# A change to a kernel

A Trainium2 kernel in raw Bass. Each change is traced through the code before it is run; then its result is given, and at the end why.

## The inputs

From the reference program:

~~~python
D_MODEL = 1024
BATCH = 1
SEQ = 512
DEPTH = 2
GRID_W = 64
CTX_LEN = 256
N_MIXERS = 4
GROUP_WIDTH = D_MODEL // N_MIXERS
MIX_WIDTH = N_MIXERS * GROUP_WIDTH
HEAD_DIM = 64
D_FF = 4 * D_MODEL
EPS = 1e-6
NEG_INF = -1e30
ROPE_BASE = 10000.0
DA_HEADS = GROUP_WIDTH // HEAD_DIM
DA_QK_DIM = HEAD_DIM // 2
DA_V_DIM = HEAD_DIM
DA_Q_BLOCK = 128
HG_HEADS = 4
HG_DK = GROUP_WIDTH // HG_HEADS
HG_DV = GROUP_WIDTH // HG_HEADS
HG_CHUNK = 64
NA_HEADS = GROUP_WIDTH // HEAD_DIM
NA_KH = 8
NA_KW = 16
NA_Q_BLOCK_W = 16
NA_BAND_W = 2 * NA_KW
SW_HEADS = GROUP_WIDTH // HEAD_DIM
SW_KV_HEADS = 2
SW_GROUPS = SW_HEADS // SW_KV_HEADS
SW_WINDOW = 128
SW_BLOCK = 128
IN_SIZES = (GROUP_WIDTH, GROUP_WIDTH, GROUP_WIDTH,
            GROUP_WIDTH, GROUP_WIDTH, GROUP_WIDTH, GROUP_WIDTH, GROUP_WIDTH,
            GROUP_WIDTH, GROUP_WIDTH, GROUP_WIDTH,
            SW_HEADS * HEAD_DIM, SW_KV_HEADS * HEAD_DIM, SW_KV_HEADS * HEAD_DIM)
IN_COLS = sum(IN_SIZES)
def setup_inputs(seed: int = 0) -> dict:
    key = jax.random.key(seed)
    ks = jax.random.split(key, 24)
    def nrm(k, shape, s):
        return s * jax.random.normal(k, shape, jnp.float32)
    def gain(k, shape):
        return 1.0 + 0.02 * jax.random.normal(k, shape, jnp.float32)
    L = DEPTH
    return {
        'x': nrm(ks[0], (BATCH, SEQ, D_MODEL), 1.0),
        'c': nrm(ks[1], (BATCH, D_MODEL), 1.0),
        'ctx': nrm(ks[2], (BATCH, CTX_LEN, D_MODEL), 1.0),
        'c_ctx': nrm(ks[3], (D_MODEL,), 1.0),
        'w_mod': nrm(ks[4], (L, D_MODEL, 6 * D_MODEL), 0.5 * D_MODEL ** -0.5),
        'b_mod': nrm(ks[5], (L, 6 * D_MODEL), 0.01),
        'norm1_g': gain(ks[6], (L, D_MODEL)),
        'norm2_g': gain(ks[7], (L, D_MODEL)),
        'w_in': nrm(ks[8], (L, D_MODEL, IN_COLS), D_MODEL ** -0.5),
        'w_out': nrm(ks[9], (L, MIX_WIDTH, D_MODEL), MIX_WIDTH ** -0.5),
        'da_q_gain': gain(ks[10], (L, DA_QK_DIM)),
        'da_k_gain': gain(ks[11], (L, DA_QK_DIM)),
        'da_lambda': nrm(ks[12], (L, 4, DA_QK_DIM), 0.1),
        'da_sub_gain': gain(ks[13], (L, DA_V_DIM)),
        'hg_lb_logits': nrm(ks[14], (L, 2, GROUP_WIDTH), 0.5),
        'hg_out_gain': gain(ks[15], (L, HG_DV)),
        'na_q_gain': gain(ks[16], (L, HEAD_DIM)),
        'na_k_gain': gain(ks[17], (L, HEAD_DIM)),
        'na_rpb': nrm(ks[18], (L, NA_HEADS, 2 * NA_KH - 1, 2 * NA_KW - 1), 0.1),
        'sw_q_gain': gain(ks[19], (L, HEAD_DIM)),
        'sw_k_gain': gain(ks[20], (L, HEAD_DIM)),
        'sw_sink': nrm(ks[21], (L, SW_HEADS), 1.0),
        'w_ff1': nrm(ks[22], (L, D_MODEL, D_FF), D_MODEL ** -0.5),
        'w_ff2': nrm(ks[23], (L, D_FF, D_MODEL), D_FF ** -0.5),
    }
def setup_inputs(seed=0):
    import zlib
    import numpy as np
    out = dict(_drawn_inputs(seed))
    spreads = {}
    factors = {'norm1_g': 8.0,
     'norm2_g': 4.432,
     'da_q_gain': 8.0,
     'da_k_gain': 8.0,
     'da_lambda': 3.409,
     'da_sub_gain': 64.0,
     'hg_out_gain': 8.0,
     'na_q_gain': 8.0,
     'na_k_gain': 8.0,
     'na_rpb': 23.101,
     'sw_q_gain': 8.0,
     'sw_k_gain': 8.0,
     'sw_sink': 8.0}
    for name, (base, spread) in spreads.items():
        noise = np.random.default_rng([zlib.crc32(name.encode()), seed]).standard_normal(out[name].shape)
        drawn = base * np.exp(spread * noise) if base else spread * noise
        out[name] = jnp.asarray(drawn.astype(out[name].dtype))
    for name, factor in factors.items():
        out[name] = (out[name] * factor).astype(out[name].dtype)
    return out
~~~

## The kernel

This version passes the check below. Parts that the changes do not touch are left out, as marked.

~~~python
import math
from contextlib import ExitStack
import numpy as np
import concourse.bass as bass
from concourse import mybir
F32 = mybir.dt.float32
F32R = mybir.dt.float32r
U8 = mybir.dt.uint8
ALU = mybir.AluOpType
ACT = mybir.ActivationFunctionType
AX = mybir.AxisListType
P = 128
D = 1024
KT = D // P
LAT, CTX = 512, 256
T = LAT + CTX
DEPTH = 2
GW = 256
UC = 256
# ... lines 20 to 25 left out
SEGS = ((0, LAT), (LAT, T))
# ... lines 27 to 33 left out
C_SW = 6 * P + 4 * LAT
C_NA = C_SW + 2 * P
C_SGN = C_NA + 96
NCF = C_SGN + 2
# ... lines 38 to 46 left out
    for hd, cp, cc, cs in ((32, C_P32, C_CA, C_SA), (64, C_P64, C_CS, C_SS)):
# ... lines 48 to 76 left out
def chunks_of(u):
    l = u[1]
    lat_only = l == DEPTH - 1
    if u[0] == "mod":
        return ["row", "turn"]
    if u[0] in ("out", "ff1", "ff2"):
        return [(ct, s) for ct in range(2) for s in range(1 if lat_only else 2)]
    if u[2] in ("DAv", "HGi"):
        return [("tok", tt) for tt in range(6)]
    if lat_only and u[2] in ("NAq", "SWq", "DAq", "HGg", "HGq"):
        return [(ct, 0) for ct in range(2)]
    return [(ct, s) for ct in range(2) for s in range(2)]
# ... lines 89 to 135 left out
def build(nc, t):
# ... lines 137 to 178 left out
    with ctx:
# ... lines 180 to 192 left out
        xT, _ = place("xT", [P, KT, T])
        cf, _ = place("cf", [P, NCF])
        cb, _ = place("cb", [P, NCB], U8)
        raw, _ = place("raw", [P, 2, KT, UC])
        whi, _ = place("whi", [P, 2, KT, UC], F32R)
        wlo, _ = place("wlo", [P, 2, KT, UC], F32R)
        pcol, _ = place("pcol", [P, DEPTH, NROWS[0]])
        pcol2, _ = place("pcol2", [P, DEPTH, NROWS2])
        mods, _ = place("mods", [P, DEPTH, 48, 2])
        mrow, _ = place("mrow", [2, UC])
        silu_c, _ = place("silu_c", [P, KT, 2])
        siluw, _ = place("siluw", [P, 16])
        amod, _ = place("amod", [P, KT, 2])
        lamv, _ = place("lamv", [P, DEPTH, 4, 32])
        lamt, _ = place("lamt", [P, 2, 32])
        lams, _ = place("lams", [P, 4])
        nlam, _ = place("nlam", [P, 1])
        sink, _ = place("sink", [P, DEPTH, 4])
        gq, _ = place("gq", [P, 4])
        lbt, _ = place("lbt", [P, 6, 4])
        small, _ = place("small", [P, 32])
        epsc, _ = place("epsc", [P, 1])
        x0 = at[0]
        xhi, _ = place("xhi", [P, KT, T], F32R)
        xlo, _ = place("xlo", [P, KT, T], F32R)
        scratch0 = at[0]
        hhi, e = place("hhi", [P, KT, T], F32R, scratch0)
        hlo, e = place("hlo", [P, KT, T], F32R, e)
        frel, _ = place("frel", [P, 2, LAT], F32, e)
        mix, _ = place("mix", [P, KT, T], F32, scratch0)
# ... lines 223 to 227 left out
        KB = 1024
# ... lines 229 to 233 left out
        bias, _ = place("bias", [P, 3, 4, 256], F32, s0 + 24 * KB)
# ... lines 235 to 239 left out
        phase("NA", s0 + 36 * KB, [("xr", [P, 4, T]), ("vt", [P, 2, T]), ("y", [P, 2, T]), ("v", [P, 9, 256])])
# ... lines 241 to 251 left out
        gp = ctx.enter_context(nc.psum_tensor("gp", [P, 2, 512], F32))
        sp_ = ctx.enter_context(nc.psum_tensor("sp", [P, 4, 512], F32))
        tp = ctx.enter_context(nc.psum_tensor("tp", [P, 512], F32))
        op_ = ctx.enter_context(nc.psum_tensor("op", [P, 512], F32))
# ... lines 256 to 262 left out
        group_done = sem("group_done")
# ... lines 264 to 266 left out
        out_done = sem("out_done")
        S = {}
        counts = {"params2": 16 * (DEPTH * (2 * DEPTH + 2 * 4 + 6 * 2 + 2) + 1)}
        dense_before = {}
        PER_LAYER = {"HG_" + n: c for n, c in dict(
            tot=1, kready=4, interread=4, ke=4, cumdone=4, oms=2, a=42, decay=1, osq=2, fa=4, qexp=4, eg=4, lev=36, levk=36, cleared=1,
            ktcopied=6, kexp=4, dexp=36, oread=6, d=36, kt=6, state=22, orstd=2, aused=42, uread=12, u=12, inter=2,
            lastd=4, lnf=4, qe=4, sc=42, qdup=16 * 8).items()}
        for which in (1, 2):
# ... lines 276 to 282 stand in the diff
                S[key] = sem(key)
            return S[key]
        def upto(l, name, value):
            return ls(l, name), value + l * PER_LAYER.get(name, 0)
        N = lambda u, c: group_no[u, c]
        def wait_used(eng, u):
            eng.wait_ge(group_done, N(u, "row" if u[0] == "mod" else chunks_of(u)[-1]) + 1)
        def wait_read(eng, u, n=None):
            if n is None:
                for n in sorted(N(u, c) for c in chunks_of(u)[-2:]):
# ... lines 293 to 295 left out
        bank = lambda n: gp[:, group_bank[n], :]
        ident = cf[:, C_ID:C_ID + P]
        def jobs_of(m, l):
            jobs = []
            last = l == DEPTH - 1
            if m == "NA":
                for h in range(4):
                    rows = slice(64 * (h % 2), 64 * (h % 2) + 64)
                    q, k = buf("NA", "xr")[rows, h // 2, :], buf("NA", "xr")[rows, 2 + h // 2, :]
                    v = lambda i, h=h: buf("NA", "v")[:, i, 64 * h:64 * h + 64]
                    for cbk in range(4):
                        band = (0, 8, 24, 32)[cbk]
                        jobs.append(dict(q=[q[:, P * cbk:P * cbk + P]], segs=[(0, 256, [k[:, 8 * band:8 * band + 256]], 0),
                                                                              (256, 256, [k[:, LAT:T]], 256)],
                                         bias=(0, 256, bias[:, (0, 1, 1, 2)[cbk], h, :]), rest=(256, 256, 256), n=512,
                                         v=[v(i) for i in ((0, 1), (4, 5), (5, 6), (2, 3))[cbk]] + [v(7), v(8)],
                                         head=h, out=("grid", cbk), rows=rows))
                    for qt in range(0 if last else 2):
                        c = LAT + P * qt
                        jobs.append(dict(q=[q[:, c:c + P]], segs=[(0, 256, [k[:, LAT:T]], 0)], bias=None,
                                         rest=(0, 256, 0), n=256, v=[v(7), v(8)], head=h, out=("plain", c), rows=rows))
            if m == "SW":
                for h in range(4):
# ... lines 319 to 322 left out
                    for n in range(4):
# ... lines 324 to 326 left out
                        if n > 0:
                            masks.append((0, cf[:, C_SW:C_SW + P]))
                        if n < 3:
                            masks.append((w - P, cf[:, C_SW + P:C_SW + 2 * P]))
# ... lines 331 to 356 left out
        MIXT = {"DA": 0, "HG": 2, "NA": 4, "SW": 6}
        JOBS = {(m, l): jobs_of(m, l) for m in ("NA", "SW", "DA") for l in range(DEPTH)}
# ... lines 359 to 363 left out
        def probs(m, n, mp=0):
            if m == "DA":
                return buf("DA", "p")[:, n % 2, mp, :]
            return buf("NAp" if m == "NA" else "SW", "p")[:, n % 2, :]
        def probs_t(m, n):
            return buf("NAp" if m == "NA" else m, "pt")[:, n % 2, :]
        def tiles_of(m):
            if m == "NA":
                return [("NAq", 0, 0), ("NAq", 1, 1), ("NAk", 0, 2), ("NAk", 1, 3)]
            if m == "SW":
                return [("SWq", 0, 0), ("SWq", 1, 1), ("SWkv", 0, 2)]
            return [("DAq", 0, 0), ("DAq", 1, 1), ("DAk", 0, 2), ("DAk", 1, 3)]
        GAIN = {"NAq": 0, "SWq": 1, "DAq": 2}
        AVG = {"NA": C_B64, "SW": C_B64, "DA": C_B32}
        ROPE = {"SW": (C_P64, C_CS, C_SS), "DA": (C_P32, C_CA, C_SA)}
        for m in ("NA", "SW", "DA"):
# ... lines 380 to 382 left out
            PER_LAYER.update({m + "_" + n: c for n, c in dict(
                sq=nt0, copied=nt0, ms=nt0, rstd=nt0, scaled=nt0, rot=nt0, rotread=nt0, ready=1, s=scored, max=scored,
                exp=scored, sfree=len(jobs0), p=len(jobs0), o=len(jobs0), oread=len(jobs0), pt=turned,
                ptcopied=turned).items()})
        PER_LAYER.update(NA_vturn=9, NA_vfree=9, SW_vturn=6, SW_vfree=6, x_final=1, lamdot=1, lamexp=1, silu_done=1)
        def tile_len(l, n):
            return LAT if l == DEPTH - 1 and n[2:] == "q" else T
        def tile_segs(l, n):
            return SEGS[:1] if tile_len(l, n) == LAT else SEGS
# ... lines 392 to 394 left out
        for m, l in JOBS:
            last_prj = {"NA": ("prj", l, "NAv"), "SW": ("prj", l, "NAv"), "DA": ("prj", l, "NAv")}[m]
            dense_before[m, l] = sum(group_bank[n] == 0 for n in range(N(last_prj, chunks_of(last_prj)[-1]) + 1))
        block = ctx.enter_context(nc.Block())
        @block.sync
        def _(sp):
            sp.dma_start(cf[:, :], t["cf"]).then_inc(consts_in, 16)
# ... lines 402 to 406 left out
            def bias_load(l):
                sp.wait_ge(*upto(l, "e2_zero", 1))
                for r in range(8):
                    sp.dma_start(e1[r:r + 1, :, :, :], t["na_rpb"][l:l + 1, :, 7 - r:15 - r, :]).then_inc(ls(l, "rpb_in"), 16)
                sp.wait_ge(*upto(l, "e2_done", 1))
                for v, off in enumerate((0, -8, -16)):
                    for qc in range(16):
                        j0 = off - qc + 15 + 16
                        sp.dma_start(bias[8 * qc:8 * qc + 8, v, :, :],
                                     e2[:, :, j0:j0 + 32, :].rearrange("p h j r -> p h (j r)")).then_inc(ls(l, "bias_in"), 16)
            for i, u in enumerate(units):
                if i >= 2:
                    w = units[i - 2]
                    if w[0] == "mod":
                        wait_used(sp, w)
                    else:
# ... lines 423 to 432 stand in the diff
            sp.wait_ge(out_done, 64)
        @block.gpsimd
        def _(pool):
            nc.gpsimd.memset(epsc[:, :], EPS).then_inc(ls(0, "eps_set"), 1)
            def hgrn(l):
                last = l == DEPTH - 1
                g = lambda name: ls(l, "HG_" + name)
                gupto = lambda name, value: upto(l, "HG_" + name, value)
                q, k_, tmp = buf("HG", "q"), buf("HG", "k"), buf("HG", "tmp")
                kd = buf("HGx", "kd")
                wait_used(pool, ("prj", l, "HGf1"))
# ... lines 444 to 448 left out
                for tt in range(ntile):
                    for j in range(6):
                        B = 1 << j
# ... lines 452 to 466 left out
                    pool.wait_ge(*gupto("qexp", h + 1))
                    nc.gpsimd.tensor_tensor(q[:, h, 0:end], q[:, h, 0:end], tmp[:, h % 2, 0:end], ALU.mult).then_inc(g("qe"), 1)
            def low(s):
                pool.wait_ge(hi_done, s + 1)
                nc.gpsimd.tensor_tensor(wlo[:, s % 2, :, :], raw[:, index[splits[s]] % 2, :, :],
                                        whi[:, s % 2, :, :].bitcast(F32), ALU.subtract).then_inc(lo_done, 1)
            for s, u in enumerate(splits):
                if u[0] == "out" and u[2] == 0:
# ... lines 475 to 480 stand in the diff
            def start_group(n):
                assert n == started[0], "groups in the planned order"
# ... lines 483 to 512 stand in the diff
                if c == "row":
                    if index[u] == 0:
                        pe.wait_ge(*upto(0, "silu_done", 1))
                    pe.wait_ge(landed[index[u] % 2], landed_at[u])
                    for k in range(KT):
                        mm = pe.matmul(bank(n)[0:2, 0:UC], silu_c[:, k, :], raw[:, index[u] % 2, k, :],
                                       start=(k == 0), stop=(k == KT - 1))
                else:
                    wait_read(pe, None, N(u, "row"))
                    for i in range(2):
                        mm = pe.transpose(bank(n)[:, 2 * i:2 * i + 2], mrow[0:2, P * i:P * i + P], cf[0:2, C_ID:C_ID + 2])
                mm.then_inc(group_done, 1)
            def fill(slot):
                for u, c in slot:
                    if u[0] == "mod":
                        modulation(u, c)
                    else:
                        dense(u, c)
            def norm_sums(l, which, ks):
                segs = SEGS[:1] if (which == 2 and l == DEPTH - 1) else SEGS
                for k in ks:
                    pe.wait_ge(*upto(l, f"sq{which}", k + 1))
                    for s, (a, b) in enumerate(segs):
                        mm = pe.matmul(sp_[:, s, 0:b - a], cf[:, C_ONE:C_ONE + P], nsq[:, k % 2, a:b],
                                       start=(k == 0), stop=(k == KT - 1))
                    mm.then_inc(ls(l, f"sq{which}_read" if k < KT - 1 else f"ms{which}"), 1)
            def head_norms(m, l):
                tiles = tiles_of(m)
# ... lines 541 to 548 stand in the diff
                        pe.wait_ge(*upto(l, m + "_scaled", i - 1))
                    for (a, b) in tile_segs(l, tiles[i][0]):
                        mm = pe.matmul(sp_[:, 2 * (i % 2) + (1 if a else 0), 0:b - a], cf[:, AVG[m]:AVG[m] + P],
                                       buf(m, "y")[:, i % 2, a:b], start=True, stop=True)
                    mm.then_inc(ls(l, m + "_ms"), 1)
                def turn(i):
                    if m == "NA":
                        return
                    pe.wait_ge(*upto(l, m + "_scaled", i + 1))
# ... lines 558 to 560 left out
                    pe.matmul((tp, op_)[i % 2][:, :], cf[:, perm:perm + P], buf(m, "xr")[:, tiles[i][2], 0:LAT],
# ... lines 562 to 569 left out
                if m == "NA":
                    u = ("prj", l, "NAv")
                    for c in chunks_of(u):
                        dense(u, c)
                    wait_read(pe, u)
                    for i in range(9):
# ... lines 576 to 578 left out
                        for ct in range(2):
                            mm = pe.transpose((tp, op_)[i % 2][:, P * ct:P * ct + P], buf("NA", "vt")[:, ct, o:o + P], ident)
                        mm.then_inc(ls(l, "NA_vturn"), 1)
                if m == "SW":
                    wait_read(pe, ("prj", l, "SWkv"))
# ... lines 584 to 589 left out
            def attention(m, l):
# ... lines 591 to 595 left out
                def scores(n):
                    j = jobs[n]
                    for mp in range(nm):
# ... lines 599 to 601 left out
                        for (o, w, ks, _) in j["segs"]:
                            mm = pe.matmul(sp_[:, 2 * (unit % 2) + o // 512, o % 512:o % 512 + w], j["q"][mp], ks[mp],
                                           start=True, stop=True)
                        mm.then_inc(ls(l, m + "_s"), 1)
                def turn(n):
# ... lines 607 to 609 left out
                    for i, (k0, k1) in enumerate(pieces(j)):
                        if b + i >= 2:
                            pe.wait_ge(*upto(l, m + "_ptcopied", b + i - 1))
                        for k in range(k0, k1):
                            mm = pe.transpose((tp, op_)[(b + i) % 2][:, P * (k - k0):P * (k - k0) + P], probs(m, n)[:, P * k:P * k + P], ident)
                        mm.then_inc(ls(l, m + "_pt"), 1)
                def weigh(n):
# ... lines 617 to 621 left out
                    for k in range(nk):
                        mm = pe.matmul(gp[j["rows"], 0, 0:P], j["v"][k], probs_t(m, n)[:, P * k:P * k + P],
                                       start=(k == 0), stop=(k == nk - 1))
                    mm.then_inc(ls(l, m + "_o"), 1)
# ... lines 626 to 637 left out
                if m == "DA":
                    for i in range(2):
                        pe.wait_ge(*upto(l, "DA_osq", i + 1))
                        for s, (a, b) in enumerate(SEGS[:1] if l == DEPTH - 1 else SEGS):
                            mm = pe.matmul(sp_[:, 2 * i + s, 0:b - a], cf[:, C_B64:C_B64 + P], buf("DA", "y")[:, i, a:b],
                                           start=True, stop=True)
                        mm.then_inc(ls(l, "DA_oms"), 1)
            def hgrn(l):
# ... lines 646 to 657 left out
                def weigh(tt, j, i):
# ... lines 659 to 661 left out
                    for h in range(4):
                        mm = pe.matmul((tp, op_)[h // 2][64 * (h % 2):64 * (h % 2) + 64, 0:P],
                                       v[:, tt, 64 * h:64 * h + 64], buf("HG", "at")[:, i % 2, h, :],
                                       start=(j == 0), stop=(j == 6))
                    mm.then_inc(g("aused"), 1)
                pend = None
                for tt in range(ntile):
                    for j in range(7):
# ... lines 670 to 674 left out
                        for h in range(4):
# ... lines 676 to 679 left out
                            mm = pe.matmul(sp_[:, idx % 4, P * h:P * h + P], kk, qq, start=True, stop=True)
                        mm.then_inc(g("sc"), 1)
# ... lines 682 to 691 left out
                def keys(i):
# ... lines 693 to 695 left out
                    for h in range(4):
                        mm = pe.transpose((tp, op_)[i % 2][:, P * h:P * h + P], k_[:, h, P * tt:P * tt + P], ident)
                    mm.then_inc(g("kt"), 1)
                pe.wait_ge(*gupto("ke", 4))
                keys(0)
                for i, tt in enumerate(STATE_TILES):
# ... lines 702 to 706 left out
                    for half in range(2):
                        for h in range(4):
                            r = slice(64 * half, 64 * half + 64)
                            mm = pe.matmul(sp_[:, 2 * (i % 2) + half, 64 * h:64 * h + 64], buf("HG", "at")[r, i % 2, h, :],
                                           v[r, tt, 64 * h:64 * h + 64], start=True, stop=True)
                        mm.then_inc(g("u"), 1)
# ... lines 713 to 715 left out
                for s in range(1 if last else 2):
                    if s:
                        pe.wait_ge(*gupto("interread", 2))
                    for c in range(8 * s, 8 if s == 0 else 12):
                        for h in range(4):
                            mm = pe.matmul((tp, op_)[h // 2][64 * (h % 2):64 * (h % 2) + 64, 64 * (c - 8 * s):64 * (c - 8 * s) + 64],
                                           buf("HGx", "s")[:, c, 64 * h:64 * h + 64], q[:, h, 64 * c:64 * c + 64],
                                           start=True, stop=True)
                    mm.then_inc(g("inter"), 1)
                for i in range(2):
                    pe.wait_ge(*gupto("osq", i + 1))
                    for s, (a, b) in enumerate(SEGS[:1] if last else SEGS):
                        mm = pe.matmul(sp_[:, 2 * i + s, 0:b - a], cf[:, C_B64:C_B64 + P], buf("HG", "tmp")[:, i, a:b],
                                       start=True, stop=True)
                    mm.then_inc(g("oms"), 1)
            pe.wait_ge(consts_in, 16)
            pe.wait_ge(params_in, 16 * 5)
            for l in range(DEPTH):
                n = NROWS[l]
                mm = pe.transpose(tp[:, P * l:P * l + n], prow[0:n, l, :], cf[0:n, C_ID:C_ID + n])
            mm.then_inc(ls(0, "pturn"), 1)
            for k in range(KT):
# ... lines 738 to 740 left out
                for s, (a, b) in enumerate(SEGS):
# ... lines 742 to 744 left out
                    for tt in range(a // P, b // P):
                        mm = pe.transpose(sp_[:, i % 4, P * tt - a:P * tt - a + P], xin[:, tt, P * k:P * k + P], ident)
                    mm.then_inc(ls(0, "xt_turned"), 1)
                modulation(("mod", 0, k // 4, k % 4), "turn")
            pe.wait_ge(params2_in, counts["params2"])
            for l in range(DEPTH):
                mm = pe.transpose(op_[:, P * l:P * l + NROWS2], prow2[:, l, :], cf[0:NROWS2, C_ID:C_ID + NROWS2])
            mm.then_inc(ls(0, "pturn2"), 1)
            for l in range(DEPTH):
                last = l == DEPTH - 1
                if l == 0:
                    norm_sums(0, 1, range(KT))
                for m in ("NA", "SW", "DA"):
                    head_norms(m, l)
                    attention(m, l)
# ... lines 760 to 775 stand in the diff
                        for c in chunks_of(u):
                            dense(u, c)
                        if q == 3 and not last and j >= 1:
                            norm_sums(l + 1, 1, (2 * j - 2, 2 * j - 1))
                if not last:
                    norm_sums(l + 1, 1, (KT - 2, KT - 1))
            pe.wait_ge(*upto(DEPTH - 1, "x_final", 1))
            for tt in range(4):
                for half in range(2):
# ... lines 785 to 787 left out
                    for k in range(4):
                        mm = pe.transpose(sp_[:, i % 4, P * k:P * k + P], xT[:, 4 * half + k, P * tt:P * tt + P], ident)
                    mm.then_inc(ls(0, "yt"), 1)
        @block.scalar
        def _(act):
# ... lines 793 to 798 left out
            def after_unit(u):
                while nexts[0] < len(splits):
# ... lines 801 to 808 left out
                    nc.scalar.activation(whi[:, s % 2, :, :], raw[:, index[v] % 2, :, :], ACT.Copy).then_inc(hi_done, 1)
            def fill(slot):
                for u, c in slot:
                    if c == ("row" if u[0] == "mod" else chunks_of(u)[-1]):
                        after_unit(u)
            def norm(l, which):
                segs = SEGS[:1] if (which == 2 and l == DEPTH - 1) else SEGS
                end = segs[-1][1]
                act.wait_ge(*upto(l, f"ms{which}", 1))
                link(nc.scalar.activation(nrs[:, 0:end], sp_[:, 0:2, :].rearrange("p b c -> p (b c)")[:, 0:end],
                                          ACT.Ln, bias=epsc[:, 0:1]))
                nc.scalar.activation(nrs[:, 0:end], nrs[:, 0:end], ACT.Exp, scale=-0.5).then_inc(ls(l, f"rstd{which}"), 1)
                sh = 0 if which == 1 else 3
                for k in range(KT):
                    act.wait_ge(*upto(l, f"nx{which}", k + 1))
                    for s, (a, b) in enumerate(segs):
                        ins = nc.scalar.activation(nt1[:, k % 2, a:b], nt1[:, k % 2, a:b], ACT.Identity,
                                                   bias=mods[:, l, 8 * sh + k, s:s + 1], scale=amod[:, k, s:s + 1])
                    link(ins)
                    nc.scalar.activation(xhi[:, k, 0:end], nt1[:, k % 2, 0:end], ACT.Copy).then_inc(ls(l, f"xhi{which}"), 1)
            def squares(l, which, ks, before=None):
                end = LAT if (which == 2 and l == DEPTH - 1) else T
                for k in ks:
                    if before:
                        for s in range(1 if end == LAT else 2):
                            wait_read(act, None, N(before, (k % 2, s)))
# ... lines 835 to 837 left out
            def head_norms(m, l):
                tiles = tiles_of(m)
                before = {"SW": "NA", "DA": "SW"}.get(m)
                if before:
                    act.wait_ge(*upto(l, before + "_oread", len(JOBS[before, l])))
                    wait_read(act, ("prj", l, {"SW": "SWkv", "DA": "DAv"}[m]))
                def square(i):
                    n, ct, slot = tiles[i]
# ... lines 846 to 848 left out
                    if m == "NA":
# ... lines 850 to 852 left out
                    if m == "NA" and ct == 1:
                        after_unit(("prj", l, n))
# ... lines 855 to 877 left out
            def attention(m, l):
                jobs = JOBS[m, l]
                nm = 2 if m == "DA" else 1
                def expo(n):
                    j = jobs[n]
                    for mp in range(nm):
# ... lines 884 to 894 left out
                        ins = nc.scalar.activation(probs(m, n, mp)[:, 0:j["n"]], src, ACT.Exp,
                                                   bias=small[:, unit % 4:unit % 4 + 1],
# ... lines 897 to 916 left out
                if m == "DA":
                    end = LAT if l == DEPTH - 1 else T
                    act.wait_ge(*upto(l, "DA_oread", len(jobs)))
                    for i in range(2):
                        nc.scalar.activation(buf("DA", "y")[:, i, 0:end], mix[:, i, 0:end], ACT.Square)\
                          .then_inc(ls(l, "DA_osq"), 1)
                    for i in range(2):
                        act.wait_ge(*upto(l, "DA_oms", i + 1))
# ... lines 925 to 927 left out
                        nc.scalar.activation(y, y, ACT.Exp, scale=-0.5).then_inc(ls(l, "DA_orstd"), 1)
            def hgrn(l):
# ... lines 930 to 934 left out
                act.wait_ge(*upto(l, "DA_final", 1))
# ... lines 936 to 941 left out
                for c in chunks_of(u):
                    n = N(u, c)
                    a, b = SEGS[c[1]]
                    act.wait_ge(group_done, n + 1)
# ... lines 946 to 948 left out
                for half in range(2):
                    u = ("prj", l, f"HGf{half}")
                    for c in chunks_of(u):
                        n = N(u, c)
                        a, b = SEGS[c[1]]
                        act.wait_ge(group_done, n + 1)
# ... lines 955 to 971 left out
                for tt in range(ntile):
                    for j in range(6):
                        B = 1 << j
# ... lines 975 to 1053 left out
            for l in range(DEPTH):
# ... lines 1055 to 1071 left out
                for i in (6, 7):
                    k = MIX_ORDER[i]
                    act.wait_ge(*upto(l, "mix_ready", i - 5))
# ... lines 1075 to 1082 left out
                for q in range(4):
                    for j in range(4):
                        u = ("ff1", l, q, j)
                        for c in chunks_of(u):
# ... lines 1087 to 1089 left out
                            act.wait_ge(group_done, n + 1)
# ... lines 1091 to 1111 left out
        def _(dve):
# ... lines 1113 to 1118 left out
            def fill(slot):
                for u, c in slot:
                    n = N(u, c)
                    dve.wait_ge(group_done, n + 1)
# ... lines 1123 to 1142 left out
            def refine(y, ms):
                link(V.scalar_tensor_tensor(out=ms, in0=ms, scalar=EPS, in1=y, op0=ALU.add, op1=ALU.mult))
                link(V.scalar_tensor_tensor(out=ms, in0=ms, scalar=-0.5, in1=y, op0=ALU.mult, op1=ALU.mult))
                return V.scalar_tensor_tensor(out=y, in0=ms, scalar=1.5, in1=y, op0=ALU.add, op1=ALU.mult)
            averages = lambda i, end: sp_[:, 2 * i:2 * i + 2, :].rearrange("p b c -> p (b c)")[:, 0:end]
            def norm(l, which):
                segs = SEGS[:1] if (which == 2 and l == DEPTH - 1) else SEGS
# ... lines 1150 to 1154 left out
                link(V.tensor_scalar(amod[:, :, :], mods[:, l, 8 * sc:8 * sc + 8, :], 1.0, None, ALU.add))
                link(V.tensor_tensor(amod[:, :, :], amod[:, :, :],
                                     pcol[:, l, grow:grow + 8].unsqueeze(2).to_broadcast([P, 8, 2]), ALU.mult))
# ... lines 1158 to 1163 left out
                for k in range(KT):
# ... lines 1165 to 1169 left out
                low(KT - 1)
            def head_norms(m, l):
                tiles = tiles_of(m)
                xr = buf(m, "xr")
                def copy(i):
                    n, ct, slot = tiles[i]
                    if m != "NA":
                        return
                    for s, (a, b) in enumerate(tile_segs(l, n)):
                        g = N(("prj", l, n), (ct, s))
                        dve.wait_ge(group_done, g + 1)
                        out, src = xr[:, slot, a:b], bank(g)[:, 0:b - a]
# ... lines 1182 to 1187 left out
                def scale(i):
                    n, ct, slot = tiles[i]
                    end = tile_len(l, n)
                    gain = gq[:, GAIN[n]:GAIN[n] + 1] if n in GAIN else \
                        pcol2[:, l, {"NAk": G_NAK, "SWkv": G_SWK, "DAk": G_DAK}[n]:][:, 0:1]
# ... lines 1193 to 1198 left out
                def rope(i):
                    if m == "NA":
                        return
                    slot = tiles[i][2]
                    _, cc, cs = ROPE[m]
                    rot = buf(m, "rot")[:, i % 2, :]
                    dve.wait_ge(*upto(l, m + "_rot", i + 1))
                    V.tensor_tensor(rot, (tp, op_)[i % 2][:, :], cf[:, cs:cs + LAT], ALU.mult).then_inc(ls(l, m + "_rotread"), 1)
                    link(V.tensor_tensor(xr[:, slot, 0:LAT], xr[:, slot, 0:LAT], cf[:, cc:cc + LAT], ALU.mult))
                    ins = V.tensor_tensor(xr[:, slot, 0:LAT], xr[:, slot, 0:LAT], rot, ALU.add)
# ... lines 1209 to 1217 left out
                if m == "NA":
                    for ct in range(2):
                        for s, (a, b) in enumerate(SEGS):
                            g = N(("prj", l, "NAv"), (ct, s))
                            dve.wait_ge(group_done, g + 1)
                            out, src = buf("NA", "vt")[:, ct, a:b], bank(g)[:, 0:b - a]
                            if s == 0:
                                out = out.rearrange("p (c r) -> p r c", r=8)
                                src = src.rearrange("p (r c) -> p r c", c=GRID)
                            ins = V.tensor_copy(out, src)
                            ins.then_inc(bank_free[group_bank[g]], 1)
                if m == "NA":
# ... lines 1230 to 1242 stand in the diff
                nm = 2 if m == "DA" else 1
                def maxima(n):
                    j = jobs[n]
                    for mp in range(nm):
                        unit = nm * n + mp
                        c = small[:, unit % 4:unit % 4 + 1]
                        dve.wait_ge(*upto(l, m + "_s", unit + 1))
                        full = sp_[:, 2 * (unit % 2):2 * (unit % 2) + 2, :].rearrange("p b c -> p (b c)")
# ... lines 1251 to 1256 left out
                        if m == "NA":
                            if j["bias"]:
                                V.tensor_tensor(p[:, 0:256], full[:, 0:256], j["bias"][2], ALU.add)
# ... lines 1260 to 1262 left out
                        else:
                            w = j["w"]
                            for o, mask in j["masks"]:
                                V.tensor_tensor(p[:, o:o + P], full[:, o:o + P], mask, ALU.add)
# ... lines 1267 to 1276 left out
                def finish(n):
# ... lines 1278 to 1281 left out
                    if m == "SW":
                        link(V.tensor_tensor(sums, sums, small[:, 8 + u0 % 4:9 + u0 % 4], ALU.add))
                    link(V.reciprocal(sums, sums))
                    p = probs(m, n)[:, 0:j["n"]]
                    if m == "DA":
# ... lines 1287 to 1289 left out
                        V.scalar_tensor_tensor(out=p, in0=probs(m, n, 1)[:, 0:j["n"]], scalar=s1, in1=p,
                                               op0=ALU.mult, op1=ALU.add).then_inc(ls(l, m + "_p"), 1)
# ... lines 1292 to 1318 left out
                if m == "DA":
                    end = LAT if l == DEPTH - 1 else T
                    for i in range(2):
                        dve.wait_ge(*upto(l, "DA_orstd", i + 1))
# ... lines 1323 to 1325 left out
                    ins.then_inc(ls(l, "DA_final"), 1)
            def hgrn(l):
# ... lines 1328 to 1342 left out
                def gates(h):
# ... lines 1344 to 1347 left out
                    for s in range(2):
                        wait_read(dve, None, N(("prj", l, f"HGf{h // 2}"), (h % 2, s)))
                    if l > 0:
                        link(V.tensor_scalar(c, c, lbt[:, 4, h:h + 1], lbt[:, 3, h:h + 1], ALU.mult, ALU.add))
                    V.tensor_scalar(k_[:, h, :], c, -1.0, 1.0, ALU.mult, ALU.add).then_inc(g("kready"), 1)
# ... lines 1353 to 1374 left out
                def products(tt, j, idx):
                    B = 1 << j
# ... lines 1377 to 1387 left out
                def differences(tt, j, idx):
                    B = 1 << j
                    nb = P // (2 * B)
                    ct = cum[:, :, P * tt:P * tt + P].rearrange("p h (n w) -> p h n w", w=2 * B)
# ... lines 1392 to 1454 left out
                for i in range(11):
                    if i in (0, 4, 6):
                        dve.wait_ge(*gupto("uread", {0: 4, 4: 8, 6: 12}[i]))
                    for r, order in ((FW, fw), (BW, bw)):
                        c, d = order[i], order[i + 1]
                        V.tensor_tensor(st[r, d, :].rearrange("p (h v) -> p h v", v=64), st[r, c, :].rearrange("p (h v) -> p h v", v=64),
                                        ref[r, :, 16 + c].unsqueeze(2).to_broadcast([64, 4, 64]), ALU.mult).then_inc(dve_step, 1)
                        steps[0] += 1
                    dve.wait_ge(dve_step, steps[0])
                    for r, order in ((FW, fw), (BW, bw)):
                        c, d = order[i], order[i + 1]
                        V.tensor_tensor(st[r, d, :], st[r, d, :], uu[r, c, :], ALU.add).then_inc(g("state"), 1)
# ... lines 1467 to 1474 left out
                for i in range(2):
# ... lines 1476 to 1480 left out
                    V.tensor_tensor(m, m, gate[:, i, 0:end], ALU.mult).then_inc(ls(l, "mix_ready"), 1)
            def mix_low(l, i):
# ... lines 1483 to 1485 left out
                V.tensor_tensor(xlo[:, k, 0:end], mix[:, k, 0:end], xhi[:, k, 0:end].bitcast(F32), ALU.subtract)\
                 .then_inc(ls(l, "mixsplit"), 1)
            def add_back(u, gate_chunk, l, link_last=False):
                for c in chunks_of(u):
# ... lines 1490 to 1493 left out
                    dve.wait_ge(group_done, n + 1)
# ... lines 1495 to 1524 left out
            V.tensor_tensor(lbt[:, 1:3, :], pcol2[:, 0, R_LB:R_LB + 8].rearrange("p (a b) -> p a b", b=4),
                            lbt[:, 0, :].unsqueeze(1).to_broadcast([P, 2, 4]), ALU.subtract).then_inc(ls(0, "lbdiff"), 1)
            for l in range(DEPTH):
# ... lines 1528 to 1538 left out
                V.tensor_reduce(lams[:, 0:2], lamt[:, :, :], AX.X, ALU.add).then_inc(ls(l, "lamdot"), 1)
# ... lines 1540 to 1547 left out
                V.memset(small[:, 18:19], 0.0).then_inc(ls(l, "e2_zero"), 1)
                norm(l, 1)
                dve.wait_ge(*upto(l, "rpb_in", 16 * 8))
                V.tensor_copy(e2[:, :, 16:47, :], e1[:, :, :, :].rearrange("p h r j -> p h j r")).then_inc(ls(l, "e2_done"), 1)
# ... lines 1552 to 1561 left out
                for q in range(4):
                    for j in range(4):
                        u = ("ff1", l, q, j)
                        for c in chunks_of(u):
# ... lines 1566 to 1568 left out
                            wait_read(dve, None, N(u, c))
# ... lines 1570 to 1585 left out
def program(nc, shapes):
    t = {n: nc.dram_tensor(f"in_{n}", shape, F32, kind="ExternalInput").ap() for n, shape in shapes.items()}
    t["cf"] = nc.dram_tensor("const_f", (P, NCF), F32, kind="ExternalInput").ap()
# ... lines 1589 to 1602 left out
~~~

## The check

Each version is built for the chip and then run in the instruction-level simulator with its race detector on. The run must end, and the outputs must be finite and agree with the reference within bounds. A version can fail by a data race, a semaphore race, a deadlock, NaN or inf, wrong values, a read of memory that it has not written, or a refusal by the build. The simulator fills memory that was never written with NaN and refuses most reads of bytes that still belong to an earlier tile. The race detector takes semaphore waits and drains, with what follows from them, as order. Queue order serves between TensorE's matmuls and transposes, except in the row-tile case below; on another engine it does not order a compute instruction's write after an earlier compute instruction's read, whatever the distance. It also counts as data races, when nothing orders them, two engines on one PSUM bank and 32-partition quadrant, reads included; two matmuls from different row tiles of one tiling mode into one bank and quadrant; and two Pool instructions in which different Q7 cores both read or both write the same 16 partitions, the cores being counted from each operand's start partition. A wait on an engine's compute instruction covers its earlier compute instructions. Most reads of SBUF or PSUM bytes last written under another tensor's name are refused, padding included.

## Change 1, to the kernel above

~~~diff
--- before.py
+++ after.py
@@ -276,7 +276,7 @@
             PER_LAYER.update({f"sq{which}": KT, f"sq{which}_read": KT - 1, f"rstd{which}": 1, f"ms{which}": 1, f"nx{which}": KT,
                               f"xhi{which}": KT, f"xn{which}": KT})
         PER_LAYER.update(h_sq=64, h_hi=64, h_split=64, mixhi=KT, mixsplit=KT, rpb_in=16 * 8, bias_in=16 * 48,
-                         e2_zero=1, e2_done=1, mix_ready=2, DA_final=1, DA_oms=2, DA_orstd=2, DA_osq=2)
+                         e2_zero=1, e2_done=1, mix_ready=2, bias_masked=12, DA_final=1, DA_oms=2, DA_orstd=2, DA_osq=2)
         def ls(l, name):
             key = name if name in PER_LAYER else f"{name}_{l}"
             if key not in S:
@@ -423,10 +423,8 @@
                         sp.wait_ge(lo_done, split_no[w] + 1)
                 for (c, n, s), src in unit_dmas(u):
                     sp.dma_start(raw[:, i % 2, :, c:c + n], src).then_inc(landed[i % 2], 16)
-                if i == 9:
-                    bias_load(0)
-                if u == ("prj", DEPTH - 1, "NAk"):
-                    bias_load(DEPTH - 1)
+                if u[0] == "prj" and u[2] == "SWq":
+                    bias_load(u[1])
             for tt in range(4):
                 sp.wait_ge(*upto(0, "y_copied", 2 * tt + 2))
                 sp.dma_start(t["out"][0, P * tt:P * tt + P, :], xin[:, tt, :]).then_inc(out_done, 16)
@@ -475,6 +473,14 @@
                     hgrn(u[1])
                 if not (u[0] == "out" and u[2] < 2):
                     low(s)
+                if u[0] == "prj" and u[2] == "NAv":
+                    pool.wait_ge(*upto(u[1], "bias_in", 16 * 48))
+                    for v in range(3):
+                        bv = bias[:, v, :, :].rearrange("p h (j r) -> p h j r", r=8)
+                        for h in range(4):
+                            nc.gpsimd.tensor_tensor(bv[:, h], bv[:, h], cf[:, C_NA + 32 * v:C_NA + 32 * v + 32]
+                                                    .unsqueeze(2).to_broadcast([P, 32, 8]), ALU.add)\
+                              .then_inc(ls(u[1], "bias_masked"), 1)
         @block.tensor
         def _(pe):
             started = [0]
@@ -483,30 +489,36 @@
                 started[0] += 1
                 if group_turn[n]:
                     pe.wait_ge(bank_free[group_bank[n]], group_turn[n])
-            def dense(u, c, ready=None):
-                n = N(u, c)
+            def dense(u, *cs, ready=None):
                 s = split_no[u] % 2
-                if c == chunks_of(u)[0]:
+                if cs[0] == chunks_of(u)[0]:
                     pe.wait_ge(lo_done, split_no[u] + 1)
-                start_group(n)
+                for c in cs:
+                    start_group(N(u, c))
                 hi, lo = (hhi, hlo) if u[0] == "ff2" else (xhi, xlo)
                 for i, k in enumerate(MIX_ORDER if u[0] == "out" else range(KT)):
                     if ready:
                         ready(i)
-                    if c[0] == "tok":
-                        a, b = P * c[1], P * c[1] + P
-                        out = bank(n)[:, 0:UC]
-                        trips = ((hi[:, k, a:b], whi[:, s, k, :]), (hi[:, k, a:b], wlo[:, s, k, :]), (lo[:, k, a:b], whi[:, s, k, :]))
-                    else:
-                        ct, (a, b) = c[0], SEGS[c[1]]
-                        out = bank(n)[:, 0:b - a]
-                        w0, w1 = P * ct, P * ct + P
-                        trips = ((whi[:, s, k, w0:w1], hi[:, k, a:b]), (whi[:, s, k, w0:w1], lo[:, k, a:b]),
-                                 (wlo[:, s, k, w0:w1], hi[:, k, a:b]))
-                    for j, (lhs, rhs) in enumerate(trips):
-                        mm = pe.matmul(out, lhs, rhs, start=(i == 0 and j == 0), stop=(i == KT - 1 and j == 2))
-                mm.then_inc(group_done, 1)
-                return mm
+                    for c in cs:
+                        if c[0] == "tok":
+                            a, b = P * c[1], P * c[1] + P
+                            out = bank(N(u, c))[:, 0:UC]
+                            trips = ((hi[:, k, a:b], whi[:, s, k, :]), (hi[:, k, a:b], wlo[:, s, k, :]), (lo[:, k, a:b], whi[:, s, k, :]))
+                        else:
+                            ct, (a, b) = c[0], SEGS[c[1]]
+                            out = bank(N(u, c))[:, 0:b - a]
+                            w0, w1 = P * ct, P * ct + P
+                            trips = ((whi[:, s, k, w0:w1], hi[:, k, a:b]), (whi[:, s, k, w0:w1], lo[:, k, a:b]),
+                                     (wlo[:, s, k, w0:w1], hi[:, k, a:b]))
+                        for j, (lhs, rhs) in enumerate(trips):
+                            mm = pe.matmul(out, lhs, rhs, start=(i == 0 and j == 0), stop=(i == KT - 1 and j == 2))
+                        if i == KT - 1:
+                            mm.then_inc(group_done, 1)
+            def dense_unit(u, ready):
+                cs = chunks_of(u)
+                dense(u, *cs[:2], ready=ready)
+                for c in cs[2:]:
+                    dense(u, c)
             def modulation(u, c):
                 n = N(u, c)
                 start_group(n)
@@ -541,8 +553,11 @@
                 def project(i):
                     n, ct, _ = tiles[i]
                     if m == "NA":
-                        for s, _ in enumerate(tile_segs(l, n)):
-                            dense(("prj", l, n), (ct, s), None if i or s else lambda k: pe.wait_ge(*upto(l, "xn1", k + 1)))
+                        if i == 0:
+                            dense_unit(("prj", l, n), lambda k: pe.wait_ge(*upto(l, "xn1", k + 1)))
+                        elif i >= 2:
+                            for s, _ in enumerate(tile_segs(l, n)):
+                                dense(("prj", l, n), (ct, s))
                 def average(i):
                     pe.wait_ge(*upto(l, m + "_sq", i + 1))
                     if i >= 2:
@@ -760,16 +775,22 @@
                 hgrn(l)
                 for j in range(4):
                     u = ("out", l, j)
-                    for i, c in enumerate(chunks_of(u)):
-                        dense(u, c, None if i or j else lambda i: pe.wait_ge(*upto(l, "mixsplit", i + 1)))
+                    if j == 0:
+                        dense_unit(u, lambda i: pe.wait_ge(*upto(l, "mixsplit", i + 1)))
+                    else:
+                        for c in chunks_of(u):
+                            dense(u, c)
                     if j >= 1:
                         norm_sums(l, 2, (2 * j - 2, 2 * j - 1))
                 norm_sums(l, 2, (KT - 2, KT - 1))
                 for q in range(4):
                     for j in range(4):
                         u = ("ff1", l, q, j)
-                        for i, c in enumerate(chunks_of(u)):
-                            dense(u, c, None if i or j or q else lambda k: pe.wait_ge(*upto(l, "xn2", k + 1)))
+                        if j == q == 0:
+                            dense_unit(u, lambda k: pe.wait_ge(*upto(l, "xn2", k + 1)))
+                        else:
+                            for c in chunks_of(u):
+                                dense(u, c)
                     pe.wait_ge(*upto(l, "h_split", (q + 1) * 8 * (1 if last else 2)))
                     for j in range(4):
                         u = ("ff2", l, q, j)
@@ -1230,13 +1251,7 @@
                     dve.wait_ge(*upto(l, "NA_vfree", 9))
                 if m == "SW":
                     dve.wait_ge(*upto(l, "SW_vfree", 6))
-                if m == "NA":
-                    dve.wait_ge(*upto(l, "bias_in", 16 * 48))
-                    for v in range(3):
-                        bv = bias[:, v, :, :].rearrange("p h (j r) -> p h j r", r=8)
-                        for h in range(4):
-                            V.tensor_tensor(bv[:, h], bv[:, h], cf[:, C_NA + 32 * v:C_NA + 32 * v + 32].unsqueeze(2)
-                                            .to_broadcast([P, 32, 8]), ALU.add)
+                    dve.wait_ge(*upto(l, "bias_masked", 12))
                 V.memset(small[:, 16:17], 0.0).then_inc(ls(l, m + "_ready"), 1)
             def attention(m, l):
                 jobs = JOBS[m, l]
~~~

### Trace

1. The diff, hunk by hunk.
 - H1: `PER_LAYER` gains `bias_masked=12`, one semaphore shared by both layers.
 - H2 (sync): `bias_load` moves from `i == 9` and the last layer's `NAk` to the point after the `SWq` load. It touches `e1`, `e2`, `bias`, `rpb_in`, `bias_in`.
 - H3 (gpsimd): after `low(s)` for `NAv`, twelve adds of `cf` masks into `bias`, each incrementing `bias_masked`.
 - H4 (tensor): `dense(u, *cs, ready=None)` can keep several groups open. `dense_unit` opens two groups, then runs the rest singly. It touches `gp` banks and `group_done`.
 - H5: `project(i)` for NA runs the whole `NAq` unit at i == 0, nothing at i == 1, and `NAk` chunks at i == 2, 3.
 - H6: `out` j == 0 and the first `ff1` unit use `dense_unit`.
 - H7 (vector): the masking block and its `bias_in` wait go, and a wait on `bias_masked` appears.

2. H1 count. `upto(l, "bias_masked", 12)` gives 12 for l = 0 and 12 + 12 = 24 for l = 1. Pool issues 3 * 4 = 12 increments per layer, on one engine. The key is in `PER_LAYER`, so `ls` gives one shared semaphore. The totals agree. Nothing else increments it.

3. H3, operand legality. `bias` and `cf` are both SBUF F32 and start at partition 0. `bv[:, h]` is [P, 32, 8]. The mask slice is 32 columns, `unsqueeze(2)` and broadcast to [P, 32, 8]. For v = 2 the slice is `C_NA + 64 : C_NA + 96`, and `C_SGN = C_NA + 96`, so it stays inside. GpSimd touches no PSUM here. Each Q7 core works on its own 16 partitions at the same start for all operands, and the twelve adds write disjoint (v, h) blocks. `out` and `in0` are the same elements, each visited once. `cf` was loaded by the `consts_in` DMA. Pool reads it after `bias_in` has reached 768. SP issued `cf` first, but issue order alone does not order completion; the Trainium skill says so for DMA queues. However, `bias_in` depends on `e2_done`, which DVE sets after `norm(l, 1)`. That depends on PE sums made after `pe.wait_ge(consts_in, 16)`. The chain reaches `cf`. Closed.

4. H3 and H2, can they wait on each other? Pool at `NAv` waits for `bias_in` 16 * 48 = 768: three v times 16 qc is 48 DMAs. SP issues them after loading `SWq`. Before that load SP waits for the unit two places back. If that unit is `NAv`, the wait is on `lo_done`, and `low(s)` stands ahead of the new `bias_in` wait, so it is met. If it is `NAk`, its low part is earlier still. The list `units` is left out, so a modulation unit between them cannot be excluded; such a unit might be used only inside NA attention. DVE waits for `rpb_in` before its NA head work, so that layout would be a cycle. No printed line places a mod there, so the question stays open and carries little weight.

5. H2, the DMA count per layer. `rpb_in` gets 8 * 16 = 128 and `bias_in` gets 768. Each layer has one `("prj", l, "SWq")`, so `bias_load` runs once per layer. The e2 handshakes are unchanged. The counts agree.

6. H4, accumulation. For layer 0 `NAq`, `dense_unit` passes cs = (0,0), (0,1). It starts both groups, then for each k runs three matmuls into each group's bank. `start` is true only for i == 0, j == 0 of each c, and `stop` only at i == 7, j == 2. Does one group's `start` clear the other's bits? The clear covers one 2 KiB bank, and `gp` is [P, 2, 512] F32, so each index is one bank. If `group_bank` alternates, the groups are in different banks. `group_bank` is left out. If both were in one bank, `start_group` for the second would wait on a release that needs the first group, a hang. `dense_before` counts bank 0 groups to hand bank 0 to attention, which suggests two banks outside attention. The increments come at i == 7 for c0 then c1, in group order, and matmuls complete in program order, so `group_done` counts stay true.

7. H4, the ready callback. `ready(i)` precedes both groups' matmuls at step i, and the callback waits `xn1` k + 1, that is 1 to 8 for layer 0. For `out`, it waits `mixsplit` i + 1 with i indexing `MIX_ORDER`, as before. Later chunks follow all eight waits on PE. Closed.

8. H5, groups produced. Layer 0: i = 0 gives (0,0), (0,1), (1,0), (1,1); i = 1 nothing; i = 2, 3 give `NAk` (0,·), (1,·). Layer 1: `chunks_of(NAq)` is (0,0), (1,0), both done at i = 0. The order `start_group` asserts is kept. In layer 0, (1,0) needs the bank that DVE frees in `copy(0)`, which waits for its own `group_done` values. No PE average is needed for that visible wait. H6: `out` at layer 1 has chunks (0,0), (1,0), both in the pair, and `cs[2:]` is empty. Closed on the printed lines.

9. H7, the new wait. Which branch holds it? The result reads:
 `if m == "NA": dve.wait_ge(*upto(l, "NA_vfree", 9))`
 `if m == "SW": dve.wait_ge(*upto(l, "SW_vfree", 6))` followed, at the same depth as that wait, by `dve.wait_ge(*upto(l, "bias_masked", 12))`.
 The removed `if m == "NA":` header was what opened the old block. The new line therefore belongs to `if m == "SW":`. With m = "NA", DVE goes from `NA_vfree` straight to `V.memset(small[:, 16:17])` and `NA_ready`, waiting on neither `bias_in` nor `bias_masked`.

10. Who reads `bias` first? The loop order is `for m in ("NA", "SW", "DA")`. In NA attention, `maxima(0)` waits `NA_s` at 1 and runs `V.tensor_tensor(p[:, 0:256], full[:, 0:256], j["bias"][2], ALU.add)`, with `bias[:, 0, 0, :]` for h = 0, cbk = 0. The SW wait comes only after the reader has finished.

11. Does some other chain order the masks before this read? `NA_s` comes from PE scores. PE's last printed Pool wait before them is `lo_done` for `NAv`, in `dense(u, c)`. In Pool's program `low(s)` for `NAv` precedes the masks, so that wait covers neither the masks nor the `bias_in` wait. `NA_vfree` and `NA_vturn` come from ACT, PE and DVE work on `NAv` data, and the head norms from their work on `NAq` and `NAk` data. The next Pool signal past the masks is `lo_done` of the following split, `SWq`, first needed on PE by a dense of `SWq` filling an attention slot. Job 0's scores need only Q and K and the ready signal; the PE lines at the start of attention are left out, but `maxima(0)` belongs to the first job. So the first NA bias reads have no order after Pool's writes.

12. Would the timing hide it? The `bias` DMAs may well land, and Pool may finish, during the long `NAk` and `NAv` projections. The values could then be right. The detector counts only waits, so the pair of Pool write and DVE read of `bias` is reported anyway. If timing were tight, the read would meet unmasked bias instead.

13. Forecast. The unordered access of step 11 is met on every schedule in layer 0 NA attention. The possible hang of step 4 and the bank question of step 6 rest on lines left out and rank below it. The expected first failure is a data race on `bias` between GpSimd's mask adds and VectorE's NA maxima.

Verdict before the run: it fails with a data race (chance of passing: 4 in 100).

### Result

The version failed with a data race.

~~~text
RaceCondition: Single-core race (core 0)
READ(bias_81) without proper synchronization with prior op WRITE(bias_81) which is Pool instruction #10, but this READ is only synchronized with Pool instructions through #9.
Prior Instruction I-571 :  PL TensorTensor wait:S[bias_in]>=768 out=[dt.float32@bias_81_set:[[3072, 128], [1, 256]]] in=[dt.float32@bias_81_set:[[3072, 128], [1, 256]], dt.float32@cf_50_set+3072:[[3170, 128], [1, 32], [0, 8]]] op=AluOpType.add  update:S[bias_masked]++1
Current Instruction I-16266 : DVE TensorTensor wait:S[NA_s]>=1 out=[dt.float32@NAp_p_91_set:[[1024, 128], [1, 256]]] in=[dt.float32@sp_set:[[2048, 128], [1, 256]], dt.float32@bias_81_set:[[3072, 128], [1, 256]]] op=AluOpType.add 
~~~

## Trying a fix

Steps 9 to 11 found this fault: I-571 is Pool's first mask add, I-16266 the bias add of `maxima(0)`. Its `NA_s` wait covers Pool only through #9, not write #10. The repair must put the `bias_masked` wait in the NA branch, before `NA_ready`.

~~~diff
--- before.py
+++ after.py
@@ -1252,4 +1252,5 @@
                 if m == "SW":
                     dve.wait_ge(*upto(l, "SW_vfree", 6))
+                if m == "NA":
                     dve.wait_ge(*upto(l, "bias_masked", 12))
                 V.memset(small[:, 16:17], 0.0).then_inc(ls(l, m + "_ready"), 1)
~~~

VectorE now waits for 12 and 24 adds before the NA reads; Pool's `bias_in` wait brings the loads into the same order. No count changes. The risk is a deadlock, if the `SWq` load needs a unit used only inside NA attention. Pool's add had already run when job 0 read `bias`, which makes that unlikely. Layer 1 repeats the pattern, but its left-out load order and a fault hidden in the paired groups remain. Chance of passing: 80 in 100.

The patched version passed the check.

The pass confirms that the moved wait closes the race and that no deadlock or second fault lay behind it in the simulator; the patched version was not run on a chip. The patch cures the fault and keeps the change's moves. The paired groups were not tested alone.

## Why change 1 failed

The deciding rule is the check's: across engines only waits and drains, with what follows from them, give order. The Trainium skill's architecture overview likewise calls unsynchronised access from independent engines a real hazard.

In the earlier kernel VectorE waited for `bias_in`, did the adds itself, and then issued the `NA_ready` memset. In change 1 neither wait stands before the NA reads, so a chip could read unmasked bias (not run).

The trace in hindsight. The forecast was right. Step 9 decided it by placing the wait in the SW branch, and step 10 named the exact read.

Step 12 is false in "The detector counts only waits": between compute instructions it takes waits and drains, with what follows from them, and queue order between TensorE's matmuls and transposes, except for two matmuls from different row tiles of one tiling mode into one bank and quadrant.

Step 4 left a hang open over the unseen `units` list, and step 6 left the bank assignment open in `group_bank`. The patched version keeps the moved load and the paired groups and passes, so neither fails in the simulator. Step 11 rested partly on left-out attention lines; the message confirms its conclusion for the first mask add.

To carry over. When work moves from the consuming engine to another engine and its block is deleted, check that the replacement wait, or another chain of waits, comes before the first reader on the path that reads, since deleting an `if` header can leave the new line in the branch above.
